# A change to a kernel

A Trainium2 kernel in Tile. Each change is traced through the code before it is run; then its result is given, and at the end why.

## The inputs

From the reference program:

~~~python
D_MODEL = 1024
BATCH = 1
SEQ = 512
DEPTH = 2
GRID_W = 64
CTX_LEN = 256
CONV_DIM = 512
CONV_K = 31
ML_HEADS = 4
ML_HEAD_DIM = 128
ML_DIM = ML_HEADS * ML_HEAD_DIM
ML_CHUNK = 128
MLA_HEADS = 8
QK_NOPE = 64
QK_ROPE = 32
V_HEAD = 64
Q_LORA = 768
KV_LORA = 256
ROPE_THETA = 10000.0
ROPE_FREQ = QK_ROPE // 4
MLA_SCALE = (QK_NOPE + QK_ROPE) ** -0.5
Q_BLOCK = 128
D_FF = 4 * D_MODEL
N_BRANCH = 3
LN_EPS = 1e-5
COLS = (2 * CONV_DIM, 3 * ML_DIM, ML_DIM, 4 * ML_HEADS, Q_LORA, KV_LORA, QK_ROPE, N_BRANCH * D_MODEL)
IN_SPLITS = tuple(int(s) for s in np.cumsum(COLS)[:-1])
N_IN = int(sum(COLS))
OFF_GIF = COLS[0] + COLS[1] + COLS[2]
kernel_name = 'hybrid_conv_mlstm_mla_block'
~~~

The reference program's inputs, by name, type and shape:

~~~text
x: float32 [1, 512, 1024]
c: float32 [1, 1024]
ctx: float32 [1, 256, 1024]
c_ctx: float32 [1024]
w_mod: float32 [2, 1024, 6144]
b_mod: float32 [2, 6144]
w_in: float32 [2, 1024, 7216]
b_in: float32 [2, 7216]
w_dw: float32 [2, 31, 512]
b_dw: float32 [2, 512]
conv_norm_g: float32 [2, 512]
conv_norm_b: float32 [2, 512]
w_conv_out: float32 [2, 512, 1024]
mlstm_norm_g: float32 [2, 512]
w_mlstm_out: float32 [2, 512, 1024]
q_norm_g: float32 [2, 768]
w_uq: float32 [2, 768, 768]
kv_norm_g: float32 [2, 256]
w_ukv: float32 [2, 256, 1024]
w_mla_out: float32 [2, 512, 1024]
w_out: float32 [2, 1024, 1024]
b_out: float32 [2, 1024]
ln1_g: float32 [2, 1024]
ln1_b: float32 [2, 1024]
w1: float32 [2, 1024, 4096]
b1: float32 [2, 4096]
w2: float32 [2, 4096, 1024]
b2: float32 [2, 1024]
ln2_g: float32 [2, 1024]
ln2_b: float32 [2, 1024]
~~~

## The kernel

This version passes the check below. Parts that the changes do not touch are left out, as marked.

~~~python
import math
import numpy as np
import concourse.bass as bass
import concourse.tile as tile
from concourse import mybir
F32 = mybir.dt.float32
F32R = mybir.dt.float32r
AF = mybir.ActivationFunctionType
OP = mybir.AluOpType
AX = mybir.AxisListType
L, D, S, SC = 2, 1024, 512, 256
T = S + SC
NT = T // 128
CD, CK, FF = 512, 31, 4096
MH = 4
AH, NOPE, ROPE, QK = 8, 64, 32, 96
QL, KVL = 768, 256
GRID_W, THETA = 64, 10000.0
EPS = 1e-5
ALPHA = (2 * L) ** 0.25
KSCALE = 128.0 ** -0.5
ASCALE = QK ** -0.5
BIG = 1e30
MT_VAL, MT_GATE, MT_K, MT_Q, MT_O, MT_CQ, MT_CKV, MT_G = 0, 4, 8, 12, 16, 20, 26, 28
N_MT = 52
VG0, VG1 = 272, 288
COLS = [("b_in", N_MT), ("b_mod", 48), ("w_dw", 4 * CK), ("b_dw", 4), ("cn_g", 4), ("cn_b", 4), ("ml_g", 4),
        ("qn_g", 6), ("kvn_g", 2), ("b_out", 8), ("ln1_g", 8), ("ln1_b", 8), ("b1", 32), ("b2", 8),
        ("ln2_g", 8), ("ln2_b", 8)]
OFF, _o = {}, 0
for _n, _w in COLS:
    OFF[_n] = _o
    _o += _w
N_COLS = _o
def build(tc, I, out, dbg=None):
    nc = tc.nc
    V, A, G, PE = nc.vector, nc.scalar, nc.gpsimd, nc.tensor
    from contextlib import ExitStack
    ctx = ExitStack()
    cp = ctx.enter_context(tc.tile_pool(name="const", bufs=1))
    wp = ctx.enter_context(tc.tile_pool(name="w", bufs=3))
    gp = ctx.enter_context(tc.tile_pool(name="gen", bufs=35))
    vp = ctx.enter_context(tc.tile_pool(name="v", bufs=12))
    mp = ctx.enter_context(tc.tile_pool(name="mw", bufs=8))
    sp = ctx.enter_context(tc.tile_pool(name="small", bufs=6))
    pp = ctx.enter_context(tc.tile_pool(name="psum", bufs=1, space=bass.MemoryType.PSUM))
    dp = ctx.enter_context(tc.tile_pool(name="dram", bufs=1, space=bass.MemoryType.DRAM))
    def slot(name, dt=F32):
        return gp.tile([128, T], dt, name=name, tag="s")
    def vtile(name):
        return vp.tile([128, 4, 129], F32, name=name, tag="v")
    def wtile(name):
        return mp.tile([128, 512], F32, name=name, tag="m")
    def pg():
        return pp.tile([128, T], F32, name="pg", tag="g", bufs=2)
    def pt():
        return pp.tile([128, 512], F32, name="pt", tag="t", bufs=4)
    def load(src, n):
        t = wp.tile([128, 1152], F32, name="wr", tag="wr")
        nc.sync.dma_start(t[:, :n], src)
        return t[:, :n]
    def mload(src):
        n = src.shape[1]
        t = mp.tile([128, 512], F32, name="ml", tag="m")
        nc.sync.dma_start(t[:, :n], src)
        return t[:, :n]
    def small(n, name, bufs=6):
        return sp.tile([128, n], F32, name=name, bufs=bufs)
    cst = cp.tile([128, 640], F32, name="cst")
    ident, mask_f, mask_b = cst[:, 0:128], cst[:, 128:256], cst[:, 256:384]
    sel_f, sel_b = cst[:, 384:512], cst[:, 512:640]
    cc = cp.tile([128, 8, 2], F32, name="cc")
    nc.sync.dma_start(cc, I["cvec"])
    rope_t = cp.tile([128, 4, 2, ROPE], F32, name="rope_t")
    cols = [cp.tile([128, N_COLS], F32, name=f"cols{l}") for l in range(L)]
    ones = cp.tile([128, 1], F32, name="ones")
    G.memset(ones, 1.0)
    mhalf = cp.tile([128, 4], F32, name="mhalf")
    G.memset(mhalf, -0.5)
    def col(l, name, i):
        o = OFF[name] + i
        return cols[l][:, o:o + 1]
    def colv(l, name, n):
        return cols[l][:, OFF[name]:OFF[name] + n]
    def late_loads():
        nc.sync.dma_start(cols[1], I["cols"][1])
        nc.sync.dma_start(rope_t, I["rope"])
    sil = cp.tile([128, 8, 32], F32, name="sil")
    G.memset(sil, 0.0)
    ct = small(16, "ct", 1)
    A.activation(ct, cc.rearrange("p a b -> p (a b)"), AF.Tanh, scale=0.5)
    ch = small(16, "ch", 1)
    V.tensor_scalar(ch, cc.rearrange("p a b -> p (a b)"), 0.5, None, op0=OP.mult)
    V.scalar_tensor_tensor(sil[:, :, 0:2], ct.rearrange("p (a b) -> p a b", b=2), 1.0,
                           ch.rearrange("p (a b) -> p a b", b=2), op0=OP.add, op1=OP.mult)
    MC = [cp.tile([128, 48, 2], F32, name=f"mod{l}") for l in range(L)]
    def mod_pieces(l, r, order=((0, 1, 2, 3),)):
        for gs in order:
            ps = pt()
            for k in range(8):
                for i, g in enumerate(gs):
                    w = wtile("wm")
                    c0 = r * 2048 + g * 512
                    nc.sync.dma_start(w, I["w_mod"][l, k * 128:(k + 1) * 128, c0:c0 + 512])
                    PE.matmul(ps[32 * i:32 * i + 32, :], sil[:, k, :], w, start=(k == 0), stop=(k == 7),
                              tile_position=(0, 32 * i))
                    if i % 2:
                        yield
            ng = len(gs)
            rows = wtile("modrows")
            A.copy(rows[:32 * ng], ps[:32 * ng])
            p2 = pt()
            for t in range(4):
                PE.transpose(p2[:, t * 32 * ng:(t + 1) * 32 * ng], rows[:32 * ng, t * 128:(t + 1) * 128],
                             ident[:32 * ng, :32 * ng])
            o = OFF["b_mod"] + r * 16
            st = gs[1] - gs[0]
            gsl = slice(gs[0], gs[-1] + 1, st)
            V.tensor_tensor(MC[l][:, r * 16:(r + 1) * 16, :].rearrange("p (g t) v -> p g t v", g=4)[:, gsl],
                            p2[:, :128 * ng].rearrange("p (t g j) -> p g t j", t=4, g=ng)[:, :, :, 0:2],
                            cols[l][:, o:o + 16].rearrange("p (g t o) -> p g t o", g=4, o=1)[:, gsl]
                            .to_broadcast([128, ng, 4, 2]), op=OP.add)
    def bc2(ap):
        n = ap.shape[1]
        return ap.rearrange("p (n o) -> p n o", o=1).to_broadcast([128, n, 2])
    def pcol(name):
        return cp.tile([128, 8, 2], F32, name=name)
    def affine(l, name, g, b, sc, sh):
        p, q = pcol(name + "p"), pcol(name + "q")
        V.scalar_tensor_tensor(p, sc, 1.0, bc2(g), op0=OP.add, op1=OP.mult)
        V.scalar_tensor_tensor(q, sc, 1.0, bc2(b), op0=OP.add, op1=OP.mult)
        V.tensor_tensor(q, q, sh, op=OP.add)
        return p, q
    def plan():
        for l in range(L):
            ng = 3 if l < L - 1 else 2
            fm = lambda i, e=V: (("fm", l, i), I["w_in_fm"][l, i], 1024, e)
            k4 = lambda nm, i: ((nm, l, i), I[nm][l, i], 1024, V)
            for j in range(4):
                yield fm(MT_VAL + j)
                yield fm(MT_GATE + j)
            for i, m in enumerate((VG0, VG0, VG1, VG1)):
                yield ("w_vg", l, i), I["w_vg"][l, i, :, :4 * m], 4 * m, V
            for i in range(MT_K, MT_K + 8):
                yield fm(i)
            for i in range(MT_G, MT_G + 24):
                yield fm(i, G)
            for i in range(MT_O, MT_O + 4):
                yield fm(i, G)
            for nm in ("w_co", "w_mo"):
                for i in range(4):
                    yield k4(nm, i)
            for i in (MT_CKV, MT_CKV + 1, *range(MT_CQ, MT_CQ + 6)):
                yield fm(i)
            for i in range(2):
                yield k4("w_ukv", i)
            for i in range(4):
                yield ("w_uq", l, i), I["w_uq"][l, i], 1152, V
            for i in range(4):
                yield k4("w_ao", i)
            for _ in range(ng):
                for i in range(8):
                    yield k4("w_out", i)
            for f in range(8):
                for j in range(4):
                    yield k4("w1", 4 * f + j)
                for _ in range(ng if f == 7 else 1):
                    for i in range(4):
                        yield ("w2", l, f, i), I["w2"][l, f, i], 1024, V
    LOOK = 2
    todo, staged = plan(), []
    def ahead(k):
        while len(staged) < k:
            p = next(todo, None)
            if p is None:
                return
            staged.append((p[0], wload(*p[1:])))
    def wget(*key):
        ahead(1)
        k, w = staged.pop(0)
        assert k == key, (k, key)
        ahead(LOOK)
        return w
    def wload(src, n, eng):
        r = wp.tile([128, 1152], F32, name="wr", tag="wr")
        nc.sync.dma_start(r[:, :n], src)
        h = wp.tile([128, 1152], F32R, name="wh", tag="wh")
        lo = wp.tile([128, 1152], F32R, name="wl", tag="wl")
        A.copy(h[:, :n], r[:, :n])
        eng.tensor_sub(lo[:, :n], r[:, :n], h[:, :n])
        return h, lo
    def mm3(ps, hs, ls, xh, xl, first, last):
        PE.matmul(ps, hs, xh, start=first, stop=False)
        PE.matmul(ps, hs, xl, start=False, stop=False)
        PE.matmul(ps, ls, xh, start=False, stop=last)
    def split(name, src, n):
        h, lo = slot(name + "h", F32R), slot(name + "l", F32R)
        A.copy(h[:, :n], src)
        V.tensor_sub(lo[:, :n], src, h[:, :n])
        return h, lo
    def gemm(w, koff, nk, act, spec):
        ps = pg()
        if isinstance(spec, int):
            spec = [(0, 512, 0), (512, spec, 512)][:1 + (spec > 512)]
        for c0, c1, o in spec:
            for k in range(nk):
                a, b = (koff + k) * 128, (koff + k + 1) * 128
                mm3(ps[:, o:o + c1 - c0], w[0][:, a:b], w[1][:, a:b], act[k][0][:, c0:c1], act[k][1][:, c0:c1],
                    k == 0, k == nk - 1)
        return ps
    def ln_groups(src, nk, groups, emit, base=0):
        for tts in groups:
            ns = []
            for tt in tts:
                c0 = tt * 128 - base
                pss, st = [], small(12, "st")
                for hf in range(nk // 4):
                    ps = pt()
                    for i in range(4):
                        PE.transpose(ps[:, i * 128:(i + 1) * 128], src[hf * 4 + i][:, c0:c0 + 128], ident)
                    V.bn_stats(st[:, hf * 6:(hf + 1) * 6], ps)
                    pss.append(ps)
                mv = small(2, "mv")
                V.bn_aggr(mv, st[:, :6 * (nk // 4)])
                rs = small(2, "rs")
                V.tensor_scalar(rs[:, 0:1], mv[:, 1:2], EPS, None, op0=OP.add)
                G.tensor_tensor(rs[:, 0:1], rs[:, 0:1], mhalf[:, 0:1], op=OP.pow)
                V.scalar_tensor_tensor(rs[:, 1:2], mv[:, 0:1], -1.0, rs[:, 0:1], op0=OP.mult, op1=OP.mult)
                row = []
                for ps in pss:
                    n = wtile("ln")
                    A.activation(n, ps, AF.Identity, bias=rs[:, 1:2], scale=rs[:, 0:1])
                    row.append(n)
                ns.append(row)
            if emit is None:
                yield tts, ns
                continue
            c0, c1 = tts[0] * 128, tts[-1] * 128 + 128
            for k in range(nk):
                ps = pt()
                for i, tt in enumerate(tts):
                    PE.transpose(ps[:, i * 128:(i + 1) * 128],
                                 ns[i][k // 4][:, (k % 4) * 128:(k % 4 + 1) * 128], ident)
                emit(k, c0, c1, ps[:, :c1 - c0])
        return
    def ln_fm(src, nk, groups, emit, base=0):
        for _ in ln_groups(src, nk, groups, emit, base):
            pass
    mods = iter(())
    def pull(k):
        for _ in range(k):
            next(mods, None)
    xs_dram = dp.tile([8, 128, T], F32, name="xs_dram")
    z_dram = dp.tile([3, 8, 128, T], F32, name="z_dram")
    from itertools import chain
    GX, GC = [0, 1, 2, 3], [4, 5]
    one_sc = pcol("one_sc")
    u = []
    xin = []
    for hf in range(2):
        pieces = mod_pieces(0, 0, ((hf, 2 + hf),))
        for _ in range(8):
            next(pieces)
        if not hf:
            nc.sync.dma_start(cst, I["consts"])
            nc.sync.dma_start(cols[0], I["cols"][0])
        next(pieces, None)
        for k in range(4 * hf, 4 * hf + 4):
            t = slot("x0")
            nc.sync.dma_start(t, I["xc"][k])
            xin.append(t)
            if k < 2:
                ahead(k + 1)
        k4 = slice(4 * hf, 4 * hf + 4)
        V.tensor_scalar(one_sc[:, k4], MC[0][:, 8 + 4 * hf:12 + 4 * hf, :], 1.0, None, op0=OP.add)
        for k in range(4 * hf, 4 * hf + 4):
            x0 = xin[k]
            uf = slot("uf")
            for v, (c0, c1) in enumerate(((0, S), (S, T))):
                A.activation(uf[:, c0:c1], x0[:, c0:c1], AF.Identity, bias=MC[0][:, k, v:v + 1],
                             scale=one_sc[:, k, v:v + 1])
            u.append(split("u", uf, T))
    late_loads()
    hbin = []
    for l in range(L):
        t = cp.tile([128, N_MT], F32, name=f"hbin{l}")
        V.tensor_scalar(t, colv(l, "b_in", N_MT), 0.5, None, op0=OP.mult)
        hbin.append(t)
    kb, bg = [], []
    for l in range(L):
        t = cp.tile([128, 4], F32, name=f"kb{l}")
        V.tensor_scalar(t, colv(l, "b_in", N_MT)[:, MT_K:MT_K + 4], KSCALE, None, op0=OP.mult)
        kb.append(t)
        t = cp.tile([128, 8], F32, name=f"bg{l}")
        V.tensor_tensor(t, colv(l, "b_in", N_MT)[:, MT_CQ:MT_CQ + 8], colv(l, "qn_g", 8), op=OP.mult)
        bg.append(t)
    hcn = []
    for l in range(L):
        t = cp.tile([128, 8], F32, name=f"hcn{l}")
        V.tensor_scalar(t, colv(l, "cn_g", 8), 0.5, None, op0=OP.mult)
        hcn.append(t)
    for l in range(L):
        full = l < L - 1
        n = T if full else S
        groups = [GX, GC] if full else [GX]
        qts = sum(groups, [])
        segs = [(0, S), (S, T)] if full else [(0, S)]
        tg_ = [([0, 1], 0, 0, 256), ([2, 3], 0, 256, 512)] + ([(GC, 1, S, T)] if full else [])
        split_spec = [(a, b, a) for _, _, a, b in tg_]
        if l == 0:
            mods = chain(mod_pieces(0, 1), mod_pieces(0, 2))
        B = lambda i: col(l, "b_in", i)
        HB = lambda i: hbin[l][:, i:i + 1]
        resid = I["xc"] if l == 0 else xs_dram
        def win(i, cols_n):
            return gemm(wget("fm", l, i), 0, 8, u, cols_n)
        bvg = cp.tile([128, VG0 + VG1], F32, name=f"bvg{l}", tag="bvg")
        nc.sync.dma_start(bvg, I["b_vg"][l:l + 1, :].to_broadcast([128, VG0 + VG1]))
        hc, ca = [], []
        for j in range(4):
            ps = win(MT_VAL + j, n)
            val = slot("val")
            A.activation(val[:, :n], ps[:, :n], AF.Identity, bias=HB(MT_VAL + j), scale=0.5)
            ps = win(MT_GATE + j, n)
            tg = slot("tg")
            A.activation(tg[:, :n], ps[:, :n], AF.Tanh, bias=HB(MT_GATE + j), scale=0.5)
            h = slot("hc")
            V.scalar_tensor_tensor(h[:, :n], tg[:, :n], 1.0, val[:, :n], op0=OP.add, op1=OP.mult)
            hc.append(h)
            pull(4)
        def conv_taps():
            for j in range(4):
                acc = slot("ca")
                ca.append(acc)
                wd = lambda t: col(l, "w_dw", j * CK + t)
                h = hc[j]
                V.tensor_scalar(acc[:, :n], h[:, :n], wd(15), col(l, "b_dw", j), op0=OP.mult, op1=OP.add)
                for d in [x for i in range(1, 16) for x in (-i, i)]:
                    for s0, s1 in ((0, S), (S, n)):
                        if s1 <= s0:
                            continue
                        a, b = max(s0, s0 - d), min(s1, s1 - d)
                        V.scalar_tensor_tensor(acc[:, a:b], h[:, a + d:b + d], wd(15 + d), acc[:, a:b],
                                               op0=OP.mult, op1=OP.add)
                    yield
        taps = conv_taps()
        def some_taps(k):
            for _ in range(k):
                next(taps, None)
        vt = []
        for tt in range(NT):
            t = vtile("vt")
            G.memset(t[:, :, 128:129], 1.0)
            vt.append(t)
        gt = slot("gt").rearrange("p (t j) -> p t j", t=NT)
        G.memset(gt, 0.0)
        kr = cp.tile([128, NT, ROPE], F32, name=f"kr{l}", tag="kr")
        for hf, w_n in ((0, VG0), (1, VG1)):
            ws = [wget("w_vg", l, hf * 2 + q) for q in range(2)]
            for tt in range(NT):
                ps = pg()
                t0 = tt * 128
                for k in range(8):
# ... lines 364 to 366 left out
                    o = ps[:, :w_n]
                    PE.matmul(o, uh[:, t0:t0 + 128], wh[:, a:b], start=(k == 0), stop=False)
                    PE.matmul(o, uh[:, t0:t0 + 128], wl[:, a:b], start=False, stop=False)
                    PE.matmul(o, ul[:, t0:t0 + 128], wh[:, a:b], start=False, stop=(k == 7))
                bo = hf * VG0
                V.tensor_tensor(vt[tt][:, 2 * hf:2 * hf + 2, 0:128], ps[:, 0:256].rearrange("p (h d) -> p h d", h=2),
                                bvg[:, bo:bo + 256].rearrange("p (h d) -> p h d", h=2), op=OP.add)
                if hf == 0:
                    V.tensor_tensor(gt[:, tt, :].rearrange("p (g j) -> p g j", g=4)[:, :, 0:4],
                                    ps[:, 256:272].rearrange("p (g j) -> p g j", g=4),
                                    bvg[:, 256:272].rearrange("p (g j) -> p g j", g=4), op=OP.add)
                else:
                    V.tensor_tensor(kr[:, tt, :], ps[:, 256:288], bvg[:, VG0 + 256:VG0 + 288], op=OP.add)
        R = slot("rows")
        for tts in ([0, 1, 2, 3], [4, 5]):
            ps = pt()
            for i, tt in enumerate(tts):
                PE.transpose(ps[:, i * 128:(i + 1) * 128], gt[:, tt, :], ident)
            c0, c1 = tts[0] * 128, tts[-1] * 128 + 128
            A.copy(R[:, c0:c1], ps[:, :c1 - c0])
        r36 = slice(0, 36)
        li, fr = R[r36], R[64:100]
# ... lines 389 to 391 left out
        A.activation(ab, ab, AF.Exp, scale=-1.0)
        ln = slot("lnr")[r36]
        A.activation(ln, ab, AF.Ln, bias=1.0)
        nd = slot("ndr")[r36]
        V.tensor_scalar(nd, ab, 1.0, None, op0=OP.add)
        V.scalar_tensor_tensor(nd, nd, 1.0, ab, op0=OP.subtract, op1=OP.subtract)
        V.tensor_scalar(lf, fr, 0.0, None, op0=OP.min)
        V.tensor_sub(lf, lf, ln)
        V.tensor_tensor(lf, lf, nd, op=OP.add)
# ... lines 401 to 403 left out
        for tt in range(NT):
            a, b = tt * 128, tt * 128 + 128
            V.tensor_tensor_scan(bc[0:4, a:b], lf[0:4, a:b], zero[0:4, a:b], 0.0, op0=OP.add, op1=OP.add)
            rv = slice(b - 1, a - 1 if a else None, -1)
            V.tensor_tensor_scan(bc[32:36, rv], lf[32:36, rv], zero[32:36, rv], 0.0, op0=OP.add, op1=OP.add)
        m = ln
# ... lines 410 to 412 left out
        V.tensor_tensor_scan(m[32:36, ::-1], lf[32:36, ::-1], li[32:36, ::-1], 0.0, op0=OP.add, op1=OP.max)
        mprev = small(NT, "mprev", 1)[r36]
        V.memset(mprev, 0.0)
        V.tensor_copy(mprev[0:4, 5:6], m[0:4, 639:640])
# ... lines 417 to 421 left out
        M_ = bc
        V.tensor_sub(M_, m, bc)
        mlast = small(NT, "mlast", 1)[r36]
        V.memset(mlast, 0.0)
        V.tensor_copy(mlast[0:4, :], M_[0:4, 127:768:128])
        V.tensor_copy(mlast[32:36, :], M_[32:36, 0:768:128])
        def chunks(ap):
            return ap.rearrange("p (t j) -> p t j", t=NT)
        def cbc(ap):
            return ap.rearrange("p (t o) -> p t o", o=1).to_broadcast([36, NT, 128])
        A_ = lf
        V.tensor_tensor(chunks(A_), cbc(mprev), chunks(M_), op=OP.subtract)
        A.activation(A_, A_, AF.Exp)
        W_ = zero
        V.tensor_tensor(chunks(W_), chunks(g_), cbc(mlast), op=OP.subtract)
        A.activation(W_, W_, AF.Exp)
        E_ = m
        A.activation(E_, m, AF.Exp, scale=-1.0)
        kinds = {}
        for name, src in (("g", g_), ("M", M_), ("A", A_), ("W", W_), ("E", E_)):
            ps = pt()
            for tt in range(NT):
                PE.transpose(ps[:, tt * 36:(tt + 1) * 36], src[:, tt * 128:(tt + 1) * 128], ident[r36, r36])
            c = cp.tile([128, NT, 2, 4], F32, name=f"col{name}{l}", tag=f"col{name}")
            pv = ps[:, :NT * 36].rearrange("p (t j) -> p t j", t=NT)
            for d in range(2):
                A.copy(c[:, :, d, :], pv[:, :, 32 * d:32 * d + 4])
            kinds[name] = c
        ast = cp.tile([128, 2, NT, 4], F32, name=f"ast{l}", tag="ast")
        for d, sel in ((0, sel_f), (1, sel_b)):
            ps = pt()
            PE.matmul(ps[:, :NT * 4], sel, kinds["A"][:, :, d, :], start=True, stop=True)
            V.tensor_copy(ast[:, d].rearrange("p t h -> p (t h)"), ps[:, :NT * 4])
        kT, qT = [], []
        for h in range(MH):
            ps = win(MT_K + h, T)
            t = slot("kT")
            A.activation(t, ps, AF.Identity, bias=kb[l][:, h:h + 1], scale=KSCALE)
            kT.append(t)
            pull(2)
        for h in range(MH):
            ps = win(MT_Q + h, n)
            t = slot("qT")
            A.activation(t[:, :n], ps[:, :n], AF.Identity, bias=B(MT_Q + h))
            qT.append(t)
            pull(2)
        pull(99)
        cst_ = [cp.tile([128, 4, 129], F32, name=f"cs{l}{d}", tag=f"cs{d}") for d in range(2)]
# ... lines 470 to 472 left out
        def mstep(j, d):
            tt = order[d][j]
            c0, c1 = tt * 128, tt * 128 + 128
            if tt in qts:
                ps = pt()
                for h in range(MH):
                    PE.transpose(ps[:, h * 128:(h + 1) * 128],
                                 kinds["M"][:, tt, d, h:h + 1].to_broadcast([128, 128]), ident)
                dm = wtile("dm")
                msk = (mask_f, mask_b)[d]
                V.tensor_tensor(dm.rearrange("p (h s) -> p h s", h=4), ps.rearrange("p (h s) -> p h s", h=4),
                                msk[:, None, :].to_broadcast([128, 4, 128]), op=OP.add)
                for h in range(MH):
                    A.activation(dm[:, h * 128:(h + 1) * 128], dm[:, h * 128:(h + 1) * 128], AF.Exp,
                                 bias=kinds["g"][:, tt, d, h:h + 1], scale=-1.0)
                ps = pt()
                for h in range(MH):
                    PE.matmul(ps[:, h * 128:(h + 1) * 128], kT[h][:, c0:c1], qT[h][:, c0:c1], start=True, stop=True)
                P = wtile("P")
                V.tensor_tensor(P, dm, ps, op=OP.mult)
                ndt = mp.tile([128, 4, 129], F32, name="ndt", tag="m")
# ... lines 494 to 563 left out
        def gate(b, mt):
            ps = win(MT_G + b * 8 + mt, n)
            t = slot("gt_")
            A.activation(t[:, :n], ps[:, :n], AF.Tanh, bias=HB(MT_G + b * 8 + mt), scale=0.5)
            return t
        sa = []
        def conv_emit(k, c0, c1, ps):
            w_ = c1 - c0
            if c0 == 0:
                sa.append((slot("sah", F32R), slot("sal", F32R)))
            th, y = wtile("th"), wtile("y")
            A.activation(th[:, :w_], ps, AF.Tanh, bias=hcn[l][:, 4 + k:5 + k], scale=hcn[l][:, k:k + 1])
            V.tensor_scalar(y[:, :w_], ps, hcn[l][:, k:k + 1], hcn[l][:, 4 + k:5 + k], op0=OP.mult, op1=OP.add)
            V.scalar_tensor_tensor(y[:, :w_], th[:, :w_], 1.0, y[:, :w_], op0=OP.add, op1=OP.mult)
            A.copy(sa[k][0][:, c0:c1], y[:, :w_])
            V.tensor_sub(sa[k][1][:, c0:c1], y[:, :w_], sa[k][0][:, c0:c1])
# ... lines 580 to 588 left out
        for h in range(MH):
# ... lines 590 to 592 left out
            ot.append(t)
        def merge(b, wname, act):
            for mp2 in range(4):
                w = wget(wname, l, mp2)
# ... lines 597 to 618 left out
        def latent(mt0, nt, gname, nn, scale):
# ... lines 620 to 633 left out
            r = cp.tile([128, NT], F32, name=f"r{gname}{l}", tag=f"r{gname}")
# ... lines 635 to 643 left out
        def rope(x, tt, nh):
            y = sp.tile([128, nh * ROPE], F32, name="ropey", bufs=2)
            yv = y.rearrange("p (h a s f) -> p h a s f", h=nh, a=2, s=2)
            c = rope_t[:, tt, 0, :]
            s_ = rope_t[:, tt, 1, :].rearrange("p (a s f) -> p a s f", a=2, s=2)
            for s in range(2):
                for a in range(2):
                    lo = a * 16 + (1 - s) * 8
                    V.tensor_tensor(yv[:, :, a, s, :], x[:, :, lo:lo + 8],
                                    s_[:, a, s, :][:, None, :].to_broadcast([128, nh, 8]), op=OP.mult)
            V.tensor_tensor(x, x, c[:, None, :].to_broadcast([128, nh, ROPE]), op=OP.mult)
            V.tensor_tensor(x, x, y.rearrange("p (h f) -> p h f", h=nh), op=OP.add)
        def head_T(raw, tts, h, name):
            hi, lo = slot(name + "h", F32R), slot(name + "l", F32R)
            for g4 in (tts[0:4], tts[4:6]):
                if not g4:
                    continue
                ps = pt()
                for i, tt in enumerate(g4):
                    PE.transpose(ps[:QK, i * 128:(i + 1) * 128], raw[tt][:, h * QK:(h + 1) * QK], ident)
                c0, c1 = g4[0] * 128, g4[-1] * 128 + 128
                A.copy(hi[:QK, c0:c1], ps[:QK, :c1 - c0])
                V.tensor_sub(lo[:QK, c0:c1], ps[:QK, :c1 - c0], hi[:QK, c0:c1])
            return hi, lo
# ... lines 668 to 675 left out
        for hf in range(2):
            w = wget("w_ukv", l, hf)
            for tt in range(NT):
# ... lines 679 to 689 left out
                else:
                    t = vp.tile([128, 512], F32, name="va", tag="v")
                    A.activation(t, ps[:, :512], AF.Copy, scale=rkv[:, tt:tt + 1])
                    va.append(t)
        heads = {}
        def prep(pr, i, what):
            h = 2 * pr + i
            heads[what, h] = head_T(qraw, qts, h, "qh") if what == "q" else head_T(kraw, list(range(NT)), h, "kh")
        for i in range(2):
            prep(0, i, "k")
        qraw = {tt: slot("qraw") for tt in qts}
        for hf in range(2):
            ws = [wget("w_uq", l, hf * 2 + q) for q in range(2)]
            for tt in qts:
                ps = pg()
                t0 = tt * 128
                for k in range(6):
                    wh, wl = ws[k // 3]
                    a, b = (k % 3) * 384, (k % 3 + 1) * 384
                    o = ps[:, :384]
                    PE.matmul(o, cq[k][0][:, t0:t0 + 128], wh[:, a:b], start=(k == 0), stop=False)
                    PE.matmul(o, cq[k][0][:, t0:t0 + 128], wl[:, a:b], start=False, stop=False)
                    PE.matmul(o, cq[k][1][:, t0:t0 + 128], wh[:, a:b], start=False, stop=(k == 5))
                A.activation(qraw[tt][:, hf * 384:(hf + 1) * 384], ps[:, :384], AF.Copy, scale=rq[:, tt:tt + 1])
                if tt < 4:
# ... lines 715 to 722 left out
        for pr in range(AH // 2):
            bl = []
            for tts, k0, k1 in [([0, 1], 0, NT), ([2, 3], 0, NT)] + ([([4, 5], 4, NT)] if full else []):
                B_ = Block()
                B_.pr, B_.tts, B_.k0, B_.nk, B_.left, B_.pts, B_.last = pr, tts, k0, k1 - k0, 4, None, False
                bl.append(B_)
            st = [[(B_, i, qi) for i in range(2) for qi in range(2)] for B_ in bl]
            order = st[0] + ([x for p in zip(st[1], st[2]) for x in p] if full else st[1])
            steps += [(pr, x) for x in order]
        def score(x):
            B_, i, qi = x
            qh, kh = heads["q", 2 * B_.pr + i], heads["k", 2 * B_.pr + i]
            tt = B_.tts[qi]
            ps, off = (pg(), 0) if B_.k0 == 0 else (pt(), 512)
            for c0, c1 in (((0, 512), (512, T)) if B_.k0 == 0 else ((512, T),)):
                mm3(ps[:, c0 - off:c1 - off], qh[0][:QK, tt * 128:tt * 128 + 128], qh[1][:QK, tt * 128:tt * 128 + 128],
                    kh[0][:QK, c0:c1], kh[1][:QK, c0:c1], True, True)
            return ps[:, :B_.nk * 128]
        def softmax(x, sv):
            B_, i, qi = x
            if B_.pts is None:
                B_.pts = [[(mp, vp)[h].tile([128, 2, 256], F32, name="PT", tag="mv"[h]) for _ in range(B_.nk // 2)]
                          for h in range(2)]
                B_.rc = small(4, "rc")
            w_ = B_.nk * 128
            mx = small(2, "mx")
            V.reduce_max(mx[:, 0:1], sv, axis=AX.X, negate=True)
            P = slot("Pa")
            A.activation(P[:, :w_], sv, AF.Exp, bias=mx[:, 0:1], accum_out=mx[:, 1:2])
            V.reciprocal(B_.rc[:, 2 * i + qi:2 * i + qi + 1], mx[:, 1:2])
            return P
        def turn(x, P):
            B_, i, qi = x
            for k4 in range(0, B_.nk, 4):
                kk = min(4, B_.nk - k4)
                p2 = pt()
                for y in range(kk):
                    PE.transpose(p2[:, y * 128:(y + 1) * 128], P[:, (k4 + y) * 128:(k4 + y + 1) * 128], ident)
                for y in range(0, kk, 2):
                    dst = B_.pts[i][(k4 + y) // 2][:, :, qi * 128:(qi + 1) * 128]
                    src = p2[:, y * 128:(y + 2) * 128].rearrange("p (k q) -> p k q", k=2)
                    if y == 0:
                        A.copy(dst, src)
                    else:
                        V.tensor_copy(dst, src)
            B_.left -= 1
        def values(B_):
            po = pt()
            for k in range(B_.nk):
                for i in range(2):
                    h = 2 * B_.pr + i
                    PE.matmul(po[64 * i:64 * i + 64, :256], va[B_.k0 + k][:, h * 64:h * 64 + 64],
                              B_.pts[i][k // 2][:, k % 2, :], start=(k == 0), stop=(k == B_.nk - 1),
                              tile_position=(0, 64 * i))
            p3 = pt()
            for y in range(4):
                PE.transpose(p3[:, y * 128:(y + 1) * 128], B_.rc[:, y:y + 1].to_broadcast([128, 128]), ident)
            rb = wtile("rb")
            for i in range(2):
                A.copy(rb[64 * i:64 * i + 64, :256], p3[64 * i:64 * i + 64, i * 256:(i + 1) * 256])
            c0, c1 = B_.tts[0] * 128, B_.tts[-1] * 128 + 128
            V.tensor_tensor(ofs[B_.pr][:, c0:c1], po[:, :256], rb[:, :256], op=OP.mult)
        AHEAD = 2
# ... lines 786 to 790 left out
        for i, (pr, x) in enumerate(steps):
            if i % per == 0:
                ofs.append(slot("of"))
            P = softmax(x, scores.pop(i))
            if pr + 1 < AH // 2 and i % per in (1, 2, 3, 4):
                prep(pr + 1, (i % per - 1) // 2, "kq"[(i % per - 1) % 2])
            if i + AHEAD < len(steps):
# ... lines 798 to 805 left out
        oT = ofs
        oT = [split("o", t[:, :n], n) for t in oT]
        mc = MC[l]
        g1h, gb1 = pcol(f"g1h{l}"), pcol(f"gb1{l}")
        V.tensor_scalar(g1h, mc[:, 16:24, :], 0.5, None, op0=OP.mult)
        V.tensor_tensor(gb1, mc[:, 16:24, :], bc2(colv(l, "b_out", 8)), op=OP.mult)
        up, uq = affine(l, f"u2{l}", colv(l, "ln1_g", 8), colv(l, "ln1_b", 8), mc[:, 32:40, :], mc[:, 24:32, :])
        ag, ab2 = cp.tile([128, 8], F32, name=f"ag{l}"), pcol(f"ab{l}")
# ... lines 814 to 816 left out
        def packed(m):
            ts = [slot("zp", F32R) for _ in range((m + 2) // 3)]
            return [ts[i // 3][:, i % 3 * 256:(i % 3 + 1) * 256] for i in range(m)]
        zg = []
        for _, _, c0, c1 in tg_:
            if c1 - c0 == 256:
                p = packed(16)
                zg.append([(p[2 * k], p[2 * k + 1]) for k in range(8)])
            else:
                zg.append([(slot("zh", F32R)[:, :c1 - c0], slot("zlo", F32R)[:, :c1 - c0]) for k in range(8)])
        for mp2 in range(4):
            w = wget("w_ao", l, mp2)
            for i in range(2):
                mt = 2 * mp2 + i
                ps = gemm(w, 4 * i, 4, oT, n)
                for (_, _, c0, c1), zz in zip(tg_, zg):
                    g = mload(z_dram[2, mt, :, c0:c1])
                    z0 = mload(z_dram[1, mt, :, c0:c1])
                    V.scalar_tensor_tensor(g, g, 1.0, ps[:, c0:c1], op0=OP.add, op1=OP.mult)
                    V.tensor_tensor(g, g, z0, op=OP.add)
                    A.copy(zz[mt][0], g)
                    V.tensor_sub(zz[mt][1], g, zz[mt][0])
        parts = [(0, 0, S), (1, S, T)][:len(groups)]
        acc = [None] * 8
        u2 = [None] * 8
        def norm1(k, c0, c1, ps):
            v = 0 if c0 < S else 1
            if c0 == 0:
                acc[k] = slot("acc")
                u2[k] = (slot("u2h", F32R), slot("u2l", F32R))
            uf = slot("uf")
            V.tensor_scalar(uf[:, c0:c1], ps, up[:, k, v:v + 1], uq[:, k, v:v + 1], op0=OP.mult, op1=OP.add)
            A.copy(u2[k][0][:, c0:c1], uf[:, c0:c1])
            G.tensor_sub(u2[k][1][:, c0:c1], uf[:, c0:c1], u2[k][0][:, c0:c1])
            A.activation(acc[k][:, c0:c1], ps, AF.Identity, bias=ab2[:, k, v:v + 1], scale=ag[:, k:k + 1])
        for (tts, v, c0, c1), zz in zip(tg_, zg):
            w_ = c1 - c0
            if w_ == 512:
                ts_ = [vp.tile([128, 512], F32, name="t1", tag="v") for _ in range(8)]
            else:
                tp = [vp.tile([128, 512], F32, name="t1", tag="v") for _ in range(4)]
                ts_ = [tp[k // 2][:, k % 2 * 256:(k % 2 + 1) * 256] for k in range(8)]
            for mt in range(8):
                ps = gemm(wget("w_out", l, mt), 0, 8, zz, [(0, w_, 0)])
                xr = mload(resid[mt, :, c0:c1])
                A.activation(xr, xr, AF.Identity, bias=gb1[:, mt, v:v + 1], scale=ALPHA)
                V.scalar_tensor_tensor(ts_[mt], ps[:, :w_], g1h[:, mt, v:v + 1], xr, op0=OP.mult, op1=OP.add)
            ln_fm(ts_, 8, [tts], norm1, c0)
        if full:
            mods = chain(*[mod_pieces(l + 1, r) for r in range(3)])
        FB, NF = 4, 8
        for f in range(NF):
            hid = []
            for j in range(FB):
                mt = f * FB + j
                first = mt < 2
                ps = gemm(wget("w1", l, mt), 0, 8, u2, split_spec if first else n)
                r = slot("r")
                A.activation(r[:, :n], ps[:, :n], AF.Relu, bias=col(l, "b1", mt))
                pull(1)
                V.tensor_tensor(r[:, :n], r[:, :n], r[:, :n], op=OP.mult)
                hid.append(split("hid", r[:, :n], n))
            if f < NF - 1:
                for mp2 in range(4):
                    w = wget("w2", l, f, mp2)
                    for i in range(2):
                        mt = 2 * mp2 + i
                        ps = gemm(w, 4 * i, 4, hid, n)
                        for v, c0, c1 in parts:
                            V.scalar_tensor_tensor(acc[mt][:, c0:c1], ps[:, c0:c1], mc[:, 40 + mt, v:v + 1],
                                                   acc[mt][:, c0:c1], op0=OP.mult, op1=OP.add)
                    pull(1)
        pull(99)
        if full:
            nmc = MC[l + 1]
            np_, nq_ = affine(l + 1, f"u1{l}", colv(l, "ln2_g", 8), colv(l, "ln2_b", 8), nmc[:, 8:16, :], nmc[:, 0:8, :])
        def last_w2(v, c0, c1):
            for mp2 in range(4):
                w = wget("w2", l, NF - 1, mp2)
                for i in range(2):
                    mt = 2 * mp2 + i
                    ps = gemm(w, 4 * i, 4, hid, [(c0, c1, 0)])
                    V.scalar_tensor_tensor(acc[mt][:, c0:c1], ps[:, :c1 - c0], mc[:, 40 + mt, v:v + 1],
                                           acc[mt][:, c0:c1], op0=OP.mult, op1=OP.add)
        if full:
            u = [None] * 8
            def norm2(k, c0, c1, ps):
                v = 0 if c0 < S else 1
                if c0 == 0:
                    u[k] = (slot("uh", F32R), slot("ul", F32R))
                if v == 0:
                    xn = slot("xn")
                    A.activation(xn[:, c0:c1], ps, AF.Identity, bias=col(l, "ln2_b", k), scale=col(l, "ln2_g", k))
                    nc.sync.dma_start(xs_dram[k, :, c0:c1], xn[:, c0:c1])
                uf = slot("uf")
                V.tensor_scalar(uf[:, c0:c1], ps, np_[:, k, v:v + 1], nq_[:, k, v:v + 1], op0=OP.mult, op1=OP.add)
                A.copy(u[k][0][:, c0:c1], uf[:, c0:c1])
                G.tensor_sub(u[k][1][:, c0:c1], uf[:, c0:c1], u[k][0][:, c0:c1])
            for tts, v, c0, c1 in tg_:
                last_w2(v, c0, c1)
                ln_fm(acc, 8, [tts], norm2)
        else:
            gb = []
            for i in range(2):
                for hf in range(2):
                    t = slot("gb")
                    nc.sync.dma_start(t[:, :512], I["ln2_row"][i:i + 1, hf * 512:(hf + 1) * 512].to_broadcast([128, 512]))
                    gb.append(t)
            for gi, (gtt, v, c0, c1) in enumerate(tg_):
                last_w2(v, c0, c1)
                for tts, ns in ln_groups(acc, 8, [gtt], None):
                    for tt, row in zip(tts, ns):
                        for hf in range(2):
                            o = hf * 512
                            e1 = V if gi and hf == 0 else G
                            e2 = V if gi else G
                            e1.tensor_tensor(row[hf], row[hf], gb[hf][:, :512], op=OP.mult)
                            e2.tensor_tensor(row[hf], row[hf], gb[2 + hf][:, :512], op=OP.add)
                            nc.sync.dma_start(out[tt * 128:(tt + 1) * 128, o:o + 512], row[hf])
    ctx.close()
def _kmaj(w, m):
    k, mm = w.shape
    return np.ascontiguousarray(w.reshape(k // 128, 128, mm // m, m).transpose(2, 1, 0, 3)).reshape(mm // m, 128, -1)
def pack(inp):
# ... lines 941 to 943 left out
    o["cvec"] = np.ascontiguousarray(np.stack([a["c"][0], a["c_ctx"]], -1).reshape(8, 128, 2).transpose(1, 0, 2))
    o["w_mod"] = np.ascontiguousarray(a["w_mod"])
    w = a["w_in"]
    c = np.cumsum([0, 2 * CD, 3 * 512, 512, 16, QL, KVL, ROPE, 3 * D])
# ... lines 948 to 952 left out
    gcols = np.concatenate([np.arange(gi, gi + 4), np.arange(gi + 8, gi + 12),
                            np.arange(gi + 4, gi + 8), np.arange(gi + 12, gi + 16)])
    i0 = np.concatenate([np.arange(v0, v0 + 256), gcols])
    i1 = np.concatenate([np.arange(v0 + 256, v0 + 512), np.arange(c[6], c[6] + ROPE)])
    b = a["b_in"]
    o["w_in_fm"] = np.stack([_kmaj(w[l][:, fidx], 128) for l in range(L)])
    vg = np.zeros((L, 4, 128, 4 * VG1), np.float32)
    for l in range(L):
        for hf, ii in ((0, i0), (1, i1)):
            ww = w[l][:, ii].reshape(2, 4, 128, len(ii)).transpose(0, 2, 1, 3).reshape(2, 128, -1)
            vg[l, 2 * hf:2 * hf + 2, :, :ww.shape[2]] = ww
    o["w_vg"] = vg
    o["b_vg"] = np.ascontiguousarray(b[:, np.concatenate([i0, i1])])
    src = {"b_in": b[:, fidx], "b_mod": a["b_mod"], "b_dw": a["b_dw"], "cn_g": a["conv_norm_g"],
           "cn_b": a["conv_norm_b"], "ml_g": a["mlstm_norm_g"], "qn_g": a["q_norm_g"], "kvn_g": a["kv_norm_g"],
           "b_out": a["b_out"], "ln1_g": a["ln1_g"], "ln1_b": a["ln1_b"], "b1": a["b1"], "b2": a["b2"],
           "ln2_g": a["ln2_g"], "ln2_b": a["ln2_b"]}
    cols = np.zeros((L, 128, N_COLS), np.float32)
    for name, n in COLS:
        if name == "w_dw":
            v = a["w_dw"].transpose(0, 2, 1).reshape(L, 4, 128, CK).transpose(0, 2, 1, 3).reshape(L, 128, 4 * CK)
        else:
            v = src[name].reshape(L, n, 128).transpose(0, 2, 1)
        cols[:, :, OFF[name]:OFF[name] + n] = v
    o["cols"] = cols
    def k512(name):
        ww = a[name]
        return np.ascontiguousarray(ww.reshape(L, 4, 128, 4, 2, 128).transpose(0, 3, 2, 4, 1, 5)).reshape(L, 4, 128, 1024)
# ... lines 981 to 990 left out
def consts():
    i = np.arange(128)
    r = np.zeros((128, 640), np.float32)
    r[:, 0:128] = np.eye(128)
    r[:, 128:256] = np.where(i[:, None] > i[None, :], BIG, 0)
    r[:, 256:384] = np.where(i[:, None] < i[None, :], BIG, 0)
    r[127, 384:512] = 1
    r[0, 512:640] = 1
    return r
def rope_tables():
    f = np.float32
    rows = S // GRID_W
    rr, cc = np.meshgrid(np.arange(rows, dtype=f), np.arange(GRID_W, dtype=f), indexing="ij")
    inv = (f(THETA) ** (-np.arange(8, dtype=f) / f(8))).astype(f)
    ang = (np.stack([rr.reshape(-1), cc.reshape(-1)], -1)[..., None] * inv).astype(f)
    cos, sin = np.cos(ang), np.sin(ang)
    t = np.zeros((S, 2, 2, 2, 8), f)
    t[:, 0, :, 0], t[:, 0, :, 1] = cos, cos
    t[:, 1, :, 0], t[:, 1, :, 1] = -sin, sin
    return np.ascontiguousarray(t.reshape(4, 128, 2, ROPE).transpose(1, 0, 2, 3))
def kernel(**inputs):
    import concourse.bacc as bacc
    from concourse.bass_utils import run_bass_kernel_spmd
    arrays = pack(inputs)
    nc = bacc.Bacc("TRN2", target_bir_lowering=False, num_devices=1)
    aps = {k: nc.dram_tensor(k, v.shape, F32, kind="ExternalInput").ap() for k, v in arrays.items()}
    out = nc.dram_tensor("out", (S, D), F32, kind="ExternalOutput").ap()
    with tile.TileContext(nc) as tc:
        build(tc, aps, out)
    r = run_bass_kernel_spmd(nc, [arrays], core_ids=[0])
    return r.results[0]["out"].reshape(1, S, D)
~~~

## The check

Each version is built for the chip and then run in the instruction-level simulator with its race detector on. The run must end, and the outputs must be finite and agree with the reference within bounds. A version can fail by a data race, a semaphore race, a deadlock, NaN or inf, wrong values, a read of memory that it has not written, or a refusal by the build. The simulator fills memory that was never written with NaN and refuses most reads of bytes that still belong to an earlier tile. Tile gives a tile its slot at its first write; tiles of one tag take their slots in the order in which the code first writes them, while other ready work may be reordered; a deadlock over slots is found when the kernel is built. The race detector takes semaphore waits and drains, with what follows from them, as order. Queue order serves between TensorE's matmuls and transposes, except in the row-tile case below; on another engine it does not order a compute instruction's write after an earlier compute instruction's read, whatever the distance. It also counts as data races, when nothing orders them, two engines on one PSUM bank and 32-partition quadrant, reads included; two matmuls from different row tiles of one tiling mode into one bank and quadrant; and two Pool instructions in which different Q7 cores both read or both write the same 16 partitions, the cores being counted from each operand's start partition. A wait on an engine's compute instruction covers its earlier compute instructions. Most reads of SBUF or PSUM bytes last written under another tensor's name are refused, padding included.

## Change 1, to the kernel above

~~~diff
--- before.py
+++ after.py
@@ -120,6 +120,30 @@
                             p2[:, :128 * ng].rearrange("p (t g j) -> p g t j", t=4, g=ng)[:, :, :, 0:2],
                             cols[l][:, o:o + 16].rearrange("p (g t o) -> p g t o", g=4, o=1)[:, gsl]
                             .to_broadcast([128, ng, 4, 2]), op=OP.add)
+    def mod_slow(l, r):
+        nv = 1 if (l == L - 1 and r) else 2
+        for g in range(4):
+            av = [wtile("mda") for _ in range(nv)]
+            for k in range(8):
+                w = wtile("wm")
+                c0 = r * 2048 + g * 512
+                nc.sync.dma_start(w, I["w_mod"][l, k * 128:(k + 1) * 128, c0:c0 + 512])
+                for v in range(nv):
+                    if k == 0:
+                        V.tensor_scalar(av[v], w, sil[:, k, v:v + 1], None, op0=OP.mult)
+                    else:
+                        V.scalar_tensor_tensor(av[v], w, sil[:, k, v:v + 1], av[v], op0=OP.mult, op1=OP.add)
+                if k % 2:
+                    yield
+            ps = pt()
+            for t in range(4):
+                for v in range(nv):
+                    PE.matmul(ps[:, t * nv + v:t * nv + v + 1], av[v][:, t * 128:(t + 1) * 128], ones, start=True, stop=True)
+            i0 = r * 16 + 4 * g
+            o = OFF["b_mod"] + i0
+            V.tensor_tensor(MC[l][:, i0:i0 + 4, 0:nv], ps[:, :4 * nv].rearrange("p (t v) -> p t v", v=nv),
+                            cols[l][:, o:o + 4].rearrange("p (t o) -> p t o", o=1).to_broadcast([128, 4, nv]),
+                            op=OP.add)
     def bc2(ap):
         n = ap.shape[1]
         return ap.rearrange("p (n o) -> p n o", o=1).to_broadcast([128, n, 2])
@@ -863,7 +887,7 @@
                 V.scalar_tensor_tensor(ts_[mt], ps[:, :w_], g1h[:, mt, v:v + 1], xr, op0=OP.mult, op1=OP.add)
             ln_fm(ts_, 8, [tts], norm1, c0)
         if full:
-            mods = chain(*[mod_pieces(l + 1, r) for r in range(3)])
+            mods = chain(*[mod_slow(l + 1, r) for r in range(3)])
         FB, NF = 4, 8
         for f in range(NF):
             hid = []
~~~

### Trace

1. The diff, hunk by hunk.
- Hunk 1 adds `mod_slow(l, r)`. It takes tiles `av` and `w` of tag "m" (pool `mp`, 8 slots), a PSUM tile `pt()` (tag "t", 4 slots), reads `sil`, `ones` and `cols[l]`, and writes `MC[l][:, i0:i0 + 4, 0:nv]`.
- Hunk 2 replaces `mod_pieces` by `mod_slow` in the chain built under `if full:`. That branch runs at l = 0 only, so the calls are `mod_slow(1, 0)`, `mod_slow(1, 1)` and `mod_slow(1, 2)`. Layer 0 keeps `mod_pieces`.

2. The value of `nv`. The line is `nv = 1 if (l == L - 1 and r) else 2`, with l = 1 and L - 1 = 1. For r = 0 it gives 2; for r = 1 and r = 2 it gives 1.

3. The accumulation. `sil` is [128, 8, 32]; it is zeroed by `G.memset(sil, 0.0)` and columns 0:2 are then written. `sil[:, k, v:v + 1]` is a [128, 1] fp32 pointer scalar in SBUF, starting at partition 0 like `w` and `av[v]`. At k = 0, `tensor_scalar` overwrites all 512 columns of `av[v]`, so nothing unwritten is read. At k = 1 to 7 the op adds `w * sil` in place. After k = 7, `av[v][p, c]` is the sum over k of `w_mod[l, k*128 + p, c0 + c] * sil[p, k, v]`. The column base `c0 = r * 2048 + g * 512` runs from 0 (r = 0, g = 0) through 2560 (r = 1, g = 1) to 5632 (r = 2, g = 3), ending at 6144 = 48 × 128, which matches the width of `b_mod`.

4. The partition sum. `PE.matmul(ps[:, t * nv + v:...], av[v][:, t * 128:(t + 1) * 128], ones, start=True, stop=True)` computes lhsT.T @ rhs: [128, 128] transposed times `ones` [128, 1]. Output partition j holds the sum over p for weight column c0 + 128t + j. That is the modulation for tile index r*16 + 4g + t, which is `i0 + t`. Both operands are fp32 SBUF tiles and the output is fp32 PSUM; `G.memset(ones, 1.0)` wrote `ones`.
Do the repeated starts in one bank spoil each other? The Trainium skill, "PSUM — Partial Sum Buffer", states that a first matmul clears the written-bits of the bank and not its data. Each matmul here is a group of one, so columns 0 to 7 (nv = 2) or 0 to 3 (nv = 1) keep their values. All have K = 128 and so belong to one row tile. The VectorE read `ps[:, :4 * nv]` covers exactly the written columns and is the op's only PSUM tensor input.

5. Slots of tag "m". A group holds `nv` accumulators, at most 2, across its yields, and 8 `wm` tiles stream through the other 6 slots. Each `wm` is released after its VectorE ops, which need only the DMA and `av`. The order of first writes is `wm` (k = 0), then `av[0]`, `av[1]`, so a slot is free for each. Between the pulls the MLP loop uses `pg`, `slot` and `wget`, none of tag "m". The last tiles of `norm1`'s `ln_fm` are released by PE transposes written earlier in the code. `pt()` is held only from the matmuls to the add, with no yield between them. No cycle over slots forms.

6. Yields against pulls. `if k % 2: yield` gives 4 yields per group, 16 per r and 48 in all. The MLP loop pulls 32 times after the Relu and 7 × 4 = 28 times in the `w2` loop, 60 in all, followed by `pull(99)`. The chain is drained before `affine(l + 1, ...)` is traced.

7. Neighbours on VectorE. The new ops sit between `V.tensor_tensor(r, r, r)`, the `split` subtractions and the `acc` updates. They share no tile with those ops. The in-place chain on `av[v]` is a dependency within one tile, for which Tile emits the waits.

8. What is written in `MC[1]`, shape [128, 48, 2].
- r = 0: g = 0 to 3 give i0 = 0, 4, 8, 12 and write `[:, 0:16, 0:2]`, both v.
- r = 1: i0 = 16, 20, 24, 28 write `[:, 16:32, 0:1]`.
- r = 2: i0 = 32, 36, 40, 44 write `[:, 32:48, 0:1]`.
The replaced `mod_pieces` wrote `[:, :, :, 0:2]` for every r. After the change the only printed writer of `MC[1]` is `mod_slow`, and `MC[1][:, 16:48, 1]` receives no write. `MC[1]` is a tile of the constant pool under its own name `mod1`.

9. Readers at the end of layer 0. `affine(l + 1, ..., nmc[:, 8:16, :], nmc[:, 0:8, :])` reads indices 0 to 15 with both v. Step 8 shows r = 0 wrote all of them, so `np_` and `nq_` are sound.

10. Readers in layer 1, where `mc = MC[1]`. Do they keep to v = 0? The diff leaves these lines as they were:
- `V.tensor_scalar(g1h, mc[:, 16:24, :], 0.5, None, op0=OP.mult)`
- `V.tensor_tensor(gb1, mc[:, 16:24, :], bc2(colv(l, "b_out", 8)), op=OP.mult)`
- `affine(l, f"u2{l}", ..., mc[:, 32:40, :], mc[:, 24:32, :])`
Each takes `:` in the last dimension, so both v are read, and none stands under `if full`. The first reads 16 elements per partition, and 8 of them (index 16 to 23, v = 1) were never written. The `affine` call reads unwritten v = 1 elements at indices 24 to 39. This happens on every schedule, since no ordering supplies a missing writer.

11. Where would those values travel? In layer 1, `tg_` holds two groups with v = 0 and `parts` is `[(0, 0, S)]`. `norm1` has c0 = 0 or 256, below S, so v = 0. `g1h[:, mt, v:v + 1]`, `gb1[:, mt, v:v + 1]`, `up`, `uq` and `mc[:, 40 + mt, v:v + 1]` are then read at v = 0 only. NaN taken from the v = 1 elements would land in `g1h`, `gb1`, `up` and `uq` at v = 1 and would not reach `out`. The fault is the read itself and the NaN it yields on the way. Lines 814 to 816, which form `ag` and `ab2`, are left out and play no part in the verdict.

12. Space. No tag or pool is added: `mda` and `wm` are [128, 512] fp32 under tag "m", within its slot size. No sum is needed.

13. Weighing. The new arithmetic, the slots and the PSUM use close in steps 3 to 7, and the reads of layer 0 close in step 9. One fault remains and it is certain: the `g1h` line in layer 1 reads `MC[1][:, 16:24, 1]`, which nothing wrote. The check lists a read of memory that the version has not written as a failure. The same bytes hold NaN, so a report of NaN on the way ranks second. A pass would need the read to go unreported, as the output uses only v = 0. The forecast is a failure by a read of unwritten memory at `V.tensor_scalar(g1h, mc[:, 16:24, :], ...)` in layer 1.

Verdict before the run: it reads memory that it has not written, or goes out of bounds (chance of passing: 12 in 100).

### Result

The version read memory that it had not written, or went out of bounds.

~~~text
RuntimeError: Attempt to read data for sbuf tensor mod1_96 (id: 17) accessed memory that's partially uninitialized
~~~

## Trying a fix

Step 10 found it: `mod1_96` is `MC[1]`, whose `[:, 16:48, 1]` has no writer while the `g1h`, `gb1` and `affine` lines read both v. Left-out lines 814 to 816 likely read it too, so one fill at the tile covers more than narrowing the printed reads.

~~~diff
--- before.py
+++ after.py
@@ -95,4 +95,5 @@
                            ch.rearrange("p (a b) -> p a b", b=2), op0=OP.add, op1=OP.mult)
     MC = [cp.tile([128, 48, 2], F32, name=f"mod{l}") for l in range(L)]
+    G.memset(MC[L - 1][:, 16:48, 1:2], 0.0)
     def mod_pieces(l, r, order=((0, 1, 2, 3),)):
         for gs in order:
~~~

The memset writes the 32 elements per partition that `mod_slow` skips, so all 96 of `MC[1]` have a writer before layer 1 reads them. Their zeros stay in v = 1 of the derived tiles, which layer 1 never applies. `mod_slow` writes other elements, no space is added, and Tile orders the memset before the readers. What remains is a later fault that the stopped run could not show, a race or a value out of bounds. Chance of passing: 90 in 100.

The patched version passed the check.

The pass confirms that one fill of the skipped elements suffices for every reader, and no later fault showed; a chip run was not made. The patch cures the unwritten read and gives up no part of the change: the v = 1 products for r = 1 and r = 2 stay uncomputed. The zeros are placeholders; in `up` and `uq`, where `affine` adds 1.0, they give the columns of `ln1_g` and `ln1_b` at v = 1 and not zeros. That lines 814 to 816 read `MC[1]` was a guess at left-out lines, which the pass does not settle.

## Why change 1 failed

The deciding rule comes from the check: a VectorE read of memory that the version has not written fails, even where the extra elements are never used. Before the change these lines were protected by `mod_pieces`, whose output took `:` in the last dimension of `MC[l]`, and so both v, for every r.

On a chip (not run) the elementwise ops would carry stale v = 1 values into v = 1 slots that no printed line uses, so only the checker objects.

The trace in hindsight. Step 10 decided it, by setting the `:` of the readers against the ranges of step 8. The counts of steps 3 and 6 hold: 48 yields, 60 pulls, last base 5632, end 6144. Step 8 quotes the wrong slice for `mod_pieces`: `[:, :, :, 0:2]` stands on its PSUM input `p2`, while its output is cut from `MC[l][:, r * 16:(r + 1) * 16, :]`. That it wrote both v is right.

The first result settled the doubt of step 13: the read was refused, and no NaN was reported. It did not name the instruction; the `g1h` line is likely, as the first printed reader. That the program was built bears out step 5 on slots.

The first run stopped before any comparison. The patched version passed, which supports the arithmetic of steps 3 and 4 within the bounds of the check. Step 11 traced the v = 1 values over printed lines only. No second fault showed.

To carry over. When a rewritten producer writes a narrower slice of a tile in some cases (here `0:nv` for `:`), list every later read of that tile and compare its slice with the written range, including reads whose extra elements are never used.
